# A change to a kernel

A Trainium2 kernel in Tile for eight cores. Each change is traced through the code before it is run; then its result is given, and at the end why.

## The inputs

From the reference program:

~~~python
D_MODEL = 1024
BATCH = 1
SEQ = 1024
DEPTH = 1
GRID_W = 64
CTX_LEN = 256
DA_HEADS = 4
DA_HEAD_DIM = 64
DA_V_DIM = 2 * DA_HEAD_DIM
DA_WIDTH = DA_HEADS * DA_V_DIM
HG_HEADS = 4
HG_HEAD_DIM = 128
HG_WIDTH = HG_HEADS * HG_HEAD_DIM
MIX_WIDTH = DA_WIDTH + HG_WIDTH
IN_WIDTH = 3 * DA_WIDTH + 5 * HG_WIDTH
SPLITS = (DA_WIDTH, 2 * DA_WIDTH, 3 * DA_WIDTH, 3 * DA_WIDTH + HG_WIDTH,
          3 * DA_WIDTH + 2 * HG_WIDTH, 3 * DA_WIDTH + 3 * HG_WIDTH, 3 * DA_WIDTH + 4 * HG_WIDTH)
CTX_KV_END = 3 * DA_WIDTH + 3 * HG_WIDTH
CTX_SPLITS = (DA_WIDTH, 2 * DA_WIDTH, 2 * DA_WIDTH + HG_WIDTH, 2 * DA_WIDTH + 2 * HG_WIDTH)
CHUNK = 64
Q_BLOCK = 128
N_EXPERTS = 16
CAPACITY_FACTOR = 2
EXPERT_FF = 1024
ROPE_THETA = 10000.0
NORM_EPS = 1e-6
kernel_name = "hybrid_diffattn_hgrn2_ecmoe_dit_layer"
_drawn_inputs = setup_float32
def setup_float32(seed: int = 0) -> dict:
    key = jax.random.key(0)
    ks = jax.random.split(key, 24)
    D = D_MODEL
    def nrm(k, shape, scale):
        return jax.random.normal(k, shape, jnp.float32) * scale
    return {
        "x": nrm(ks[0], (BATCH, SEQ, D), 1.0),
        "c": nrm(ks[1], (BATCH, D), 1.0),
        "ctx": nrm(ks[2], (BATCH, CTX_LEN, D), 1.0),
        "c_ctx": nrm(ks[3], (D,), 1.0),
        "w_ada": nrm(ks[4], (DEPTH, D, 6 * D), 0.5 * D ** -0.5),
        "b_ada": nrm(ks[5], (DEPTH, 6 * D), 0.02),
        "norm_pre_mix": 1.0 + nrm(ks[6], (DEPTH, D), 0.05),
        "norm_post_mix": 1.0 + nrm(ks[7], (DEPTH, D), 0.05),
        "norm_pre_ffn": 1.0 + nrm(ks[8], (DEPTH, D), 0.05),
        "norm_post_ffn": 1.0 + nrm(ks[9], (DEPTH, D), 0.05),
        "w_in": nrm(ks[10], (DEPTH, D, IN_WIDTH), D ** -0.5),
        "da_lambda_q1": nrm(ks[11], (DEPTH, DA_HEAD_DIM), 0.1),
        "da_lambda_k1": nrm(ks[12], (DEPTH, DA_HEAD_DIM), 0.1),
        "da_lambda_q2": nrm(ks[13], (DEPTH, DA_HEAD_DIM), 0.1),
        "da_lambda_k2": nrm(ks[14], (DEPTH, DA_HEAD_DIM), 0.1),
        "da_subln": 1.0 + nrm(ks[15], (DEPTH, DA_V_DIM), 0.05),
        "hg_lower_bound": nrm(ks[16], (DEPTH + 1, 2, HG_WIDTH), 0.5),
        "hg_norm": 1.0 + nrm(ks[17], (DEPTH, HG_HEAD_DIM), 0.05),
        "w_out": nrm(ks[18], (DEPTH, MIX_WIDTH, D), MIX_WIDTH ** -0.5),
        "w_router": nrm(ks[19], (DEPTH, D, N_EXPERTS), D ** -0.5),
        "w_gate": nrm(ks[20], (DEPTH, N_EXPERTS, D, EXPERT_FF), D ** -0.5),
        "w_up": nrm(ks[21], (DEPTH, N_EXPERTS, D, EXPERT_FF), D ** -0.5),
        "w_down": nrm(ks[22], (DEPTH, N_EXPERTS, EXPERT_FF, D), EXPERT_FF ** -0.5),
    }
def setup_float32(seed=0):
    import zlib
    import numpy as np
    out = dict(_drawn_inputs(seed))
    spreads = {}
    factors = {'norm_post_ffn': 3.816,
     'da_lambda_k1': 2.731,
     'da_lambda_q2': 3.598,
     'da_lambda_k2': 4.412,
     'da_subln': 2.896}
    for name, (base, spread) in spreads.items():
        noise = np.random.default_rng([zlib.crc32(name.encode()), seed]).standard_normal(out[name].shape)
        drawn = base * np.exp(spread * noise) if base else spread * noise
        out[name] = jnp.asarray(drawn.astype(out[name].dtype))
    for name, factor in factors.items():
        out[name] = (out[name] * factor).astype(out[name].dtype)
    return out
def setup_inputs():
    return {k: jnp.asarray(v).astype(jnp.bfloat16) for k, v in setup_float32(0).items()}
~~~

## The kernel

This version passes the check below. Parts that the changes do not touch are left out, as marked.

~~~python
import numpy as np
import ml_dtypes
from concourse import mybir
import concourse.bass as bass
from concourse.kernels.custom_comms.mesh import (
    tile_mesh_allgather_device,
    tile_mesh_alltoall_device,
)
dt = mybir.dt
Alu = mybir.AluOpType
AF = mybir.ActivationFunctionType
AX = mybir.AxisListType
F16, F32, BF = dt.float16, dt.float32, dt.bfloat16
RG = [list(range(8))]
# ... lines 15 to 22 left out
def _tables():
# ... lines 24 to 35 left out
    ident = np.eye(128)
# ... lines 37 to 45 left out
    c16 = np.concatenate([ident, perm, tri, iot], 1).astype(np.float16)
    return rope, ropeq, sgn2, mask, c16, ident.astype(np.float32), ident.astype(ml_dtypes.bfloat16)
def kernel(tc, ins, outs):
    nc = tc.nc
    V, A, G, T = nc.vector, nc.scalar, nc.gpsimd, nc.tensor
# ... lines 51 to 56 left out
    sgn_d = nc.inline_tensor(sgn_np, name="sgn_c")
    mask_d = nc.inline_tensor(mask_np, name="mask_c")
    c16_d = nc.inline_tensor(c16_np, name="c16_c")
    id32_d = nc.inline_tensor(id32_np, name="id32_c")
    idb_d = nc.inline_tensor(idb_np, name="idb_c")
    from contextlib import ExitStack
    with ExitStack() as st:
        P = st.enter_context(tc.sbuf_pool(name="persist", bufs=1))
        W = st.enter_context(tc.sbuf_pool(name="wts", bufs=1, side="right"))
        PS = st.enter_context(tc.psum_pool(name="ps", bufs=2))
        def big(name, dtype=F32):
            n = 1536 if dtype == F32 else 3072
            return PS.tile([128, n], dtype, name=name, tag="big")
        def small(name, dtype=F32):
            n = 512 if dtype == F32 else 1024
            return PS.tile([128, n], dtype, name=name, tag="s")
        def after(d, ev):
            tc.add_manual_dep(
                d.ins, ev.ins.name, mybir.DependencyInfo(mybir.DependencyClass.Sync, mybir.DependencyReason.DATA), reason="order"
            )
        def rsqrt(out, ss, scale, tmp):
            A.activation(tmp, ss, AF.Ln, bias=eps[:, 0:1], scale=scale)
            A.activation(out, tmp, AF.Exp, scale=-0.5)
        c16 = P.tile([128, 512], F16, name="c16")
        id32 = P.tile([128, 128], F32, name="id32")
        idb = P.tile([128, 128], BF, name="idb")
        sgn = P.tile([128, 4], F32, name="sgn")
        eps = P.tile([128, 1], F32, name="eps")
        ones16 = P.tile([128, 128], BF, name="ones16")
        rows = P.tile([84, 128], BF, name="rows")
        cols = P.tile([128, 84], F32, name="cols")
        ident, perm, tri, iot = (c16[:, i * 128 : (i + 1) * 128] for i in range(4))
        A.preload_act_table_set("natural_log_exp_and_others")
        V.memset(eps[:], EPS)
        V.memset(ones16[:], 1.0)
        phA = ExitStack()
        phI = ExitStack()
        A0 = phI.enter_context(tc.sbuf_pool(name="pI", bufs=1, side="right"))
        phX = ExitStack()
        X0 = phX.enter_context(tc.sbuf_pool(name="pX", bufs=1))
        cin = X0.tile([128, 2], BF, name="cin")
        nc.scalar.dma_start(out=cin[:, 0:1], in_=ins["c"][0, bass.ds(pid * 128, 128)].unsqueeze(1))
        nc.scalar.dma_start(out=cin[:, 1:2], in_=ins["c_ctx"][bass.ds(pid * 128, 128)].unsqueeze(1))
        xown = P.tile([128, 1024], BF, name="xown")
# ... lines 101 to 113 stand in the diff
            out=rows[82:84, :],
            in_=ins["hg_lower_bound"].rearrange("l d x -> l (d x)")[:, bass.ds(dr * 512 + hd * 128, 128)],
        )
        nc.gpsimd.dma_start(out=sgn[:], in_=sgn_d.rearrange("d p f -> p d f")[:, bass.ds(dr, 1), :].rearrange("p d f -> p (d f)"))
        junk = P.tile([128, 1024], BF, name="junk")
        wv = ins["w_in"][0].rearrange("(k p) x -> p k x", p=128)
        win = {}
        late = []
        def winload(n, off):
            win[n] = A0.tile([128, 8, 128], BF, name="w_" + n)
# ... lines 124 to 129 stand in the diff
        nc.sync.dma_start(out=id32[:], in_=id32_d[:, :])
        wr = P.tile([128, 8, 16], BF, name="wr")
        nc.sync.dma_start(out=wr[:], in_=ins["w_router"][0].rearrange("(k p) x -> p k x", p=128))
        def sigmoid_chain(dst, src, scale=-1.0):
            A.activation(dst, src, AF.Exp, scale=scale)
            V.tensor_scalar(out=dst, in0=dst, scalar1=1e18, scalar2=None, op0=Alu.min)
            A.activation(dst, dst, AF.Ln, bias=1.0)
            A.activation(dst, dst, AF.Exp, scale=-1.0)
        csg = X0.tile([128, 2], F32, name="csg")
        cs16 = A0.tile([128, 2], F16, name="cs16")
        sigmoid_chain(csg[:], cin[:])
        V.tensor_tensor(out=cs16[:], in0=csg[:], in1=cin[:], op=Alu.mult)
        ssx = P.tile([128, 2], F32, name="ssx")
        rx = P.tile([128, 2], F32, name="rx")
        rt = P.tile([128, 2], F32, name="rt")
        xro = X0.tile([128, 1024], F16, name="xro")
        xco = X0.tile([32, 1024], F16, name="xco")
        V.memset(ssx[:], 1.0)
        A.activation(junk[:], xown[:], AF.Square, accum_out=ssx[:, 0:1])
        j2 = X0.tile([32, 1024], BF, name="junk2")
        V.tensor_tensor_reduce(
            out=j2[:], in0=xcown[:], in1=xcown[:], scale=1.0, scalar=0.0, op0=Alu.mult, op1=Alu.add, accum_out=ssx[0:32, 1:2],
        )
# ... lines 153 to 161 stand in the diff
                k = h * 4 + k4
# ... lines 163 to 195 stand in the diff
            V.tensor_tensor(out=gs1[:, c], in0=gs1[:, c], in1=cols[:, 0:8], op=Alu.mult)
# ... lines 197 to 219 stand in the diff
        late.append(nc.sync.dma_start(out=wvi[:, :, 0:128], in_=wv[:, :, bass.ds(hd * 128 + 1024, 128)]))
        late.append(nc.sync.dma_start(out=wvi[:, :, 128:256], in_=wv[:, :, bass.ds(hd * 128 + 2560, 128)]))
        rope = A0.tile([128, 2, 1024], F16, name="rope")
        late.append(nc.sync.dma_start(out=rope[:], in_=rope_d[:, :, :]))
        ropeq = A0.tile([128, 2, 512], F16, name="ropeq")
        late.append(nc.sync.dma_start(out=ropeq[:], in_=ropeq_d.rearrange("d p c t -> p d c t")[:, bass.ds(dr, 1)].rearrange("p d c t -> p (d c) t")))
        late.append(winload("hq", hd * 128 + 3072))
        wa2 = W.tile([128, 8192], BF, name="wa2", tag="w_gate0")
        late.append(nc.sync.dma_start(out=wa2[:, 0:4096], in_=ins["w_ada"][0, bass.ds(pid * 128, 128), 2048:6144]))
        wg_in = A0.tile([128, 8, 512], BF, name="wg_in")
        late.append(nc.sync.dma_start(out=wg_in[:], in_=wv[:, :, 3584:4096]))
        def wload(pool, n, e_, tag=None):
            w_ = pool.tile([128, 8, 1024], BF, name=f"{n}{e_}", tag=tag or f"{n}{e_}")
            src = ins["w_out"][0] if n == "w_out" else ins[n][0, e_]
            src = src.rearrange("(k p) f -> p k f", p=128)
            for q_ in range(2):
                i_ = nc.sync.dma_start(out=w_[:, 4 * q_ : 4 * q_ + 4], in_=src[:, 4 * q_ : 4 * q_ + 4])
                late.append(i_)
            return w_
        wo = wload(W, "w_out", 0)
        for i_ in late:
            after(i_, ev)
        phX.close()
        SEG = ((0, 512), (512, 512), (1024, 256))
        H0 = phA.enter_context(tc.sbuf_pool(name="pH", bufs=1, reuse_waits="tile"))
        def mm(ps, w, lo, n, ks=range(8)):
            for k in ks:
                for o in range(0, n, 512):
                    w_ = min(512, n - o)
                    T.matmul(ps[:, o : o + w_], lhsT=w[:, k, :], rhs=hT[:, k, lo + o : lo + o + w_], start=(k == 0), stop=(k == 7))
        msk = H0.tile([128, 512], dt.uint16, name="msk")
        nc.gpsimd.dma_start(out=msk[:], in_=mask_d.rearrange("d p f -> p d f")[:, bass.ds(dr, 1), :].rearrange("p d f -> p (d f)"))
        zps, kps = big("zps"), big("kps")
        for ks in (range(4), range(4, 8)):
            mm(zps, win["f"], 0, 1280, ks)
            mm(kps, win["k"], 0, 1280, ks)
        lbc = P.tile([128, 3], F32, name="lbc")
        V.tensor_tensor(out=lbc[:, 0:1], in0=cols[:, 83:84], in1=cols[:, 82:83], op=Alu.subtract)
        A.activation(lbc[:, 0:1], lbc[:, 0:1], AF.Exp)
        V.tensor_scalar(out=lbc[:, 0:1], in0=lbc[:, 0:1], scalar1=1e18, scalar2=1.0, op0=Alu.min, op1=Alu.add)
        V.reciprocal(out=lbc[:, 0:1], in_=lbc[:, 0:1])
        V.tensor_scalar(out=lbc[:, 1:2], in0=lbc[:, 0:1], scalar1=-1.0, scalar2=1.0, op0=Alu.mult, op1=Alu.add)
        V.tensor_scalar(out=lbc[:, 2:3], in0=lbc[:, 0:1], scalar1=1.0, scalar2=-1.0, op0=Alu.mult, op1=Alu.add)
        e = H0.tile([128, 1284], F32, name="e", tag="f32", bufs=3)[:, 0:1280]
# ... lines 264 to 266 left out
        A.activation(kraw[:], kps[:, 256:1280], AF.Copy)
        V.tensor_copy(out=kT[:, 0:256], in_=kps[:, 0:256])
        lf = H0.tile([128, 1284], F32, name="lf", tag="f32", bufs=3)[:, 0:1280]
        A.activation(lf[:], e[:], AF.Ln, bias=lbc[:, 0:1], scale=lbc[:, 1:2])
        kk = H0.tile([128, 1280], F16, name="kk")
# ... lines 272 to 274 left out
        V.tensor_scalar(out=lfs[:, 2:1282], in0=lf[:], scalar1=-5.4, scalar2=sgn[:, 0:1], op0=Alu.max, op1=Alu.mult)
# ... lines 276 to 278 left out
        V.tensor_tensor_scan(out=E[:], data0=lfs[:, bass.ds(1 - dr, 1282)], data1=zero[:, 0:1].to_broadcast([128, 1282]), initial=0.0, op0=Alu.add, op1=Alu.add)
        G.tensor_scalar(out=kk[:], in0=e[:], scalar1=lbc[:, 2:3], scalar2=lbc[:, 1:2], op0=Alu.mult, op1=Alu.add)
        qps = small("qps")
        hTq = hT[:, :, 256:1280].rearrange("p k (j t) -> p k j t", t=128)
# ... lines 283 to 285 left out
        A.activation(qraw[:], qps[:, 0:512], AF.Copy)
        def rope_apply(dst, raw, cs, sn):
            pr = small("pr")
# ... lines 289 to 292 left out
            G.tensor_tensor(out=t2[:], in0=raw, in1=cs, op=Alu.mult)
            V.tensor_tensor(out=dst, in0=t1[:], in1=t2[:], op=Alu.add)
# ... lines 295 to 299 left out
        for g5 in range(2):
            pv = big("pv")
            for i in range(5):
                for k in range(8):
                    tt = g5 * 5 + i
                    T.matmul(pv[:, i * 256 : i * 256 + 256], lhsT=hT[:, k, tt * 128 : tt * 128 + 128], rhs=wvi[:, k, :], start=(k == 0), stop=(k == 7))
            A.activation(vi[:, g5 * 5 : g5 * 5 + 5, :].rearrange("p a b -> p (a b)"), pv[:, 0:1280], AF.Copy)
        hqps = big("hqps")
        mm(hqps, win["hq"], 256, 1024)
        hq = H0.tile([128, 1024], F16, name="hq")
        A.activation(hq[:], hqps[:, 0:1024], AF.Copy)
        pm2 = small("pm2")
        for ch in range(16, 48):
            T.matmul(pm2[:, ch - 16 : ch - 15], lhsT=wa2[:, (ch - 16) * 128 : (ch - 15) * 128], rhs=cs16[:, 0:1], start=True, stop=True)
        modB = A0.tile([128, 32], F32, name="modB")
        modBall = A0.tile([128, 8, 32], F32, name="modBall")
        V.tensor_copy(out=modB[:], in_=pm2[:, 0:32])
        tile_mesh_allgather_device(tc, modBall[:], modB[:], "R p f -> S p R f", replica_groups=RG)
        mB = P.tile([128, 32], F32, name="mB")
        V.tensor_reduce(out=mB[:], in_=modBall[:].rearrange("p r x -> p x r"), axis=AX.X, op=Alu.add)
        V.tensor_tensor(out=mB[:], in0=mB[:], in1=cols[:, 48:80], op=Alu.add)
        wt = {("w_gate", 0): wload(W, "w_gate", 0)}
        sg = P.tile([128, 512], F16, name="sg")
        pg = small("pg")
        for h in range(4):
            for k in range(8):
                T.matmul(pg[:, h * 128 : h * 128 + 128], lhsT=wg_in[:, k, h * 128 : h * 128 + 128], rhs=hTo[:, k, :], start=(k == 0), stop=(k == 7))
        sgt = H0.tile([128, 512], F32, name="sgt")
        sigmoid_chain(sgt[:], pg[:])
        V.scalar_tensor_tensor(out=sg[:], in0=sgt[:], scalar=cols[:, 81:82], in1=pg[:], op0=Alu.mult, op1=Alu.mult)
        lam = P.tile([128, 4], F32, name="lam")
        lt = P.tile([128, 2, 64], F32, name="lt")
        V.tensor_tensor(out=lt[:], in0=lamr[:, 0:4:2, :], in1=lamr[:, 1:4:2, :], op=Alu.mult)
        V.tensor_reduce(out=lam[:, 0:2], in_=lt[:], axis=AX.X, op=Alu.add)
        A.activation(lam[:, 0:2], lam[:, 0:2], AF.Exp)
        V.tensor_tensor(out=lam[:, 2:3], in0=lam[:, 1:2], in1=lam[:, 0:1], op=Alu.subtract)
        V.tensor_scalar(out=lam[:, 2:3], in0=lam[:, 2:3], scalar1=-0.2, scalar2=None, op0=Alu.add)
        sub8 = P.tile([128, 1], F32, name="sub8")
        V.tensor_scalar(out=sub8[:], in0=cols[:, 80:81], scalar1=0.8, scalar2=None, op0=Alu.mult)
        phI.close()
        W2 = st.enter_context(tc.sbuf_pool(name="wts2", bufs=1, side="right", reuse_waits="tile"))
        wt[("w_up", 0)] = wload(W2, "w_up", 0)
        wt[("w_down", 0)] = wload(W2, "w_down", 0)
        sda = P.tile([128, 8, 64], F16, name="sda")
        rda = P.tile([128, 8, 64], F16, name="rda")
        def attend(i):
            dg = []
            Ps = []
            for sub in range(2):
                sps = big("sps")
                r0 = 64 * sub
                for lo, n in SEG:
                    T.matmul(sps[:, lo : lo + n], lhsT=qT[r0 : r0 + 64, i * 128 : i * 128 + 128], rhs=kT[r0 : r0 + 64, lo : lo + n], start=True, stop=True)
                mx = H0.tile([128, 1], F32, name="mx", tag="mx", bufs=3)
                V.tensor_reduce(out=mx[:], in_=sps[:, 0:1280], axis=AX.X, op=Alu.max)
                nm = H0.tile([128, 1], F32, name="nm", tag="nm", bufs=3)
                V.tensor_scalar(out=nm[:], in0=mx[:], scalar1=-0.125, scalar2=None, op0=Alu.mult)
                p16 = H0.tile([128, 1280], F16, name="p16", tag="p16", bufs=4)
                sm = H0.tile([128, 1], F32, name="sm", tag="sm", bufs=4)
                A.activation(p16[:], sps[:, 0:1280], AF.Exp, bias=nm[:, 0:1], scale=0.125, accum_out=sm[:])
                V.reciprocal(out=sm[:], in_=sm[:])
                if sub == 1:
                    V.tensor_tensor(out=sm[:], in0=sm[:], in1=lam[:, 2:3], op=Alu.mult)
                d_ = H0.tile([128, 128], F16, name="dg", tag="dg", bufs=4)
                V.tensor_scalar(out=d_[:], in0=ident, scalar1=sm[:, 0:1], scalar2=None, op0=Alu.mult)
                dg.append(d_)
                Ps.append(p16)
            aT = H0.tile([128, 1280], F16, name="aT", tag="aT", bufs=2)
            for lo, n in SEG:
                aps = small("aps")
                for o in range(0, n, 128):
                    for sub in range(2):
                        T.matmul(aps[:, o : o + 128], lhsT=Ps[sub][:, lo + o : lo + o + 128], rhs=dg[sub][:], start=(sub == 0), stop=(sub == 1))
                if lo == 512:
                    V.tensor_copy(out=aT[:, lo : lo + n], in_=aps[:, 0:n])
                else:
                    A.activation(aT[:, lo : lo + n], aps[:, 0:n], AF.Copy)
# ... lines 377 to 383 stand in the diff
            A.activation(osq_[:], oda[:], AF.Square)
            pn = small("pn")
            T.matmul(pn[:], lhsT=ones16[:], rhs=osq_[:], start=True, stop=True)
            rn = H0.tile([128, 512], F32, name="rn")
            rsqrt(rn[:], pn[:], 1.0 / 128, rn[:])
            V.scalar_tensor_tensor(out=sda[:].rearrange("p a b -> p (a b)"), in0=oda[:], scalar=sub8[:, 0:1], in1=rn[:], op0=Alu.mult, op1=Alu.mult)
            tile_mesh_alltoall_device(tc, rda[:], sda[:], replica_groups=RG)
        r3 = lambda a: a.rearrange("p (n c) -> p n c", c=32)
        El = r3(E[:, 257:1281])
        prv = H0.tile([128, 32], F32, name="prv")
        end = H0.tile([128, 32], F32, name="end")
        ectx = H0.tile([128, 1], F32, name="ectx")
        gch = H0.tile([128, 32], F32, name="gch")
        kw = H0.tile([128, 1280], F16, name="kw")
        V.tensor_copy(out=prv[:], in_=E[:, bass.ds(dr * 33 + 256, 993)][:, 0:993:32])
        V.tensor_copy(out=end[:], in_=E[:, bass.ds(288 - dr * 31, 993)][:, 0:993:32])
        V.tensor_copy(out=ectx[:], in_=E[:, bass.ds(256 - dr * 255, 1)])
        x32 = H0.tile([128, 1284], F32, name="x32", tag="f32", bufs=3)[:, 0:1024]
        xw = H0.tile([128, 1280], F16, name="xw", tag="xw", bufs=2)
        A.activation(xw[:, 0:256], E[:, 1:257], AF.Exp, bias=ectx[:, 0:1], scale=-1.0)
        V.tensor_tensor(out=r3(x32[:]), in0=end[:].unsqueeze(2).to_broadcast([128, 32, 32]), in1=El, op=Alu.subtract)
        A.activation(xw[:, 256:1280], x32[:], AF.Exp)
        V.tensor_tensor(out=kw[:], in0=kk[:], in1=xw[:], op=Alu.mult)
        V.tensor_tensor(out=gch[:], in0=end[:], in1=prv[:], op=Alu.subtract)
        A.activation(gch[:], gch[:], AF.Exp)
        gct = H0.tile([128, 32], F32, name="gct")
        V.tensor_scalar(out=gct[:], in0=gch[:, ::-1], scalar1=sgn[:, 1:2], scalar2=None, op0=Alu.mult)
        V.scalar_tensor_tensor(out=gct[:], in0=gch[:], scalar=sgn[:, 2:3], in1=gct[:], op0=Alu.mult, op1=Alu.add)
        kTok = H0.tile([128, 10, 128], F16, name="kTok")
        for g in range(2):
            pk = small("pk", F16)
            for i in range(5):
                T.transpose(pk[:, i * 128 : i * 128 + 128], kw[:, (g * 5 + i) * 128 : (g * 5 + i) * 128 + 128], ident)
            V.tensor_copy(out=kTok[:, g * 5 : g * 5 + 5, :].rearrange("p a b -> p (a b)"), in_=pk[:, 0:640])
        Sall = H0.tile([128, 32, 128], F16, name="Sall")
        ps0 = small("ps0")
        for i in range(2):
            T.matmul(ps0[:, 0:128], lhsT=kTok[:, i, :], rhs=vi[:, i, 128:256], start=(i == 0), stop=(i == 1))
        V.tensor_copy(out=Sall[:, bass.ds(31 * dr, 1), :].rearrange("p a b -> p (a b)"), in_=ps0[:, 0:128])
        pdS = H0.tile([128, 8, 4, 128], F16, name="pdS")
        for g in range(2):
            for j in range(4):
                pd = small("pd")
                for i in range(4):
                    r0, tt = 32 * j, 2 + g * 4 + i
                    T.matmul(pd[:, i * 128 : i * 128 + 128], lhsT=kTok[r0 : r0 + 32, tt, :], rhs=vi[r0 : r0 + 32, tt, 128:256], start=True, stop=True, tile_position=(r0, 0))
                A.activation(pdS[:, g * 4 : g * 4 + 4, j, :], pd[:].rearrange("p (a b) -> p a b", b=128), AF.Copy)
        pdf = pdS[:].rearrange("p a b c -> p (a b) c")
        nslot = [m + dr * (31 - 2 * m) for m in range(32)]
        at = lambda t_, m: t_[:, bass.ds(nslot[m], 1), :].rearrange("p a b -> p (a b)")
        for m in range(31):
            V.scalar_tensor_tensor(out=at(Sall, m + 1), in0=at(Sall, m), scalar=gct[:, m : m + 1], in1=at(pdf, m), op0=Alu.mult, op1=Alu.add)
        qx = H0.tile([128, 1024], F16, name="qx", tag="kq")
        x32b = H0.tile([128, 1284], F32, name="x32", tag="f32", bufs=3)[:, 0:1024]
# ... lines 438 to 462 stand in the diff
        vr32 = H0.tile([32, 128], F32, name="vr32")
        vr16 = H0.tile([32, 128], F16, name="vr16")
        V.tensor_copy(out=vr32[:], in_=pvr[0:32, 0:128])
        V.tensor_copy(out=vr16[:], in_=pvr[0:32, 0:128])
        DP = st.enter_context(tc.tile_pool(name="rows_d", bufs=1, space=bass.MemoryType.DRAM))
        d32 = DP.tile([8, 128], F32, name="d32")
        d16 = DP.tile([32, 128], F16, name="d16")
        nc.gpsimd.dma_start(out=d32[:, :], in_=vr32[0:8, :])
        nc.gpsimd.dma_start(out=d16[:, :], in_=vr16[:, :])
        for i in range(4):
# ... lines 473 to 483 stand in the diff
            T.transpose(pxo[:, k * 128 : k * 128 + 128], xown[:, k * 128 : k * 128 + 128], idb[:])
        A.activation(xoT, pxo[:], AF.Copy)
        plg = small("plg")
# ... lines 487 to 497 stand in the diff
        scT = H0.tile([128, 1024], F16, name="scT")
        G.memset(scT[:], 0.0)
        for g in range(2):
            pq = small("pq")
            for i in range(4):
                b = (g * 4 + i) * 128
                T.matmul(pq[:, i * 128 : i * 128 + 128], lhsT=en[:, b : b + 128], rhs=ep[:, b : b + 128], start=True, stop=True)
            V.copy_predicated(out=scT[:, g * 512 : g * 512 + 512], mask=msk[:], data=pq[:])
        attend(2)
        attend(3)
        attend_end()
        shg = P.tile([128, 8, 128], F16, name="shg")
        rhg = P.tile([128, 8, 128], F16, name="rhg")
        for g in range(2):
            pO = small("pO")
            for i in range(4):
                blk = g * 4 + i
                T.matmul(pO[:, i * 128 : i * 128 + 128], lhsT=vi[:, 2 + blk, 128:256], rhs=scT[:, blk * 128 : blk * 128 + 128], start=True, stop=False)
                for j in range(4):
# ... lines 517 to 523 stand in the diff
        inp = lambda k: rda[:, 2 * k : 2 * k + 2, :].rearrange("p a b -> p (a b)") if k < 4 else yin[:, (k - 4) * 128 : (k - 3) * 128]
        osum = Q0.tile([128, 512], F32, name="osum")
        yin = Q0.tile([128, 512], F16, name="yin")
        osq = Q0.tile([128, 512], BF, name="osq")
        rr = Q0.tile([128, 512], F32, name="rr", tag="t4", bufs=3)
        yps = big("yps")
# ... lines 530 to 540 stand in the diff
            T.matmul(yT[:, g * 512 : g * 512 + 512], lhsT=ident, rhs=zer[:], start=True, stop=False)
        oproj(range(4))
        ev = V.tensor_tensor(
            out=osum[:].rearrange("p (a b) -> p a b", a=4), in0=rhg[:, 0:8:2, :], in1=rhg[:, 1:8:2, :], op=Alu.add
        )
        A.activation(osq[:], osum[:], AF.Square)
        V.tensor_tensor(out=osum[:], in0=osum[:], in1=sg[:], op=Alu.mult)
        pss = small("pss")
        T.matmul(pss[:], lhsT=ones16[:], rhs=osq[:], start=True, stop=True)
        rsqrt(rr[:], pss[:], 1.0 / 128, rr[:])
        V.tensor_tensor(out=yin[:], in0=rr[:], in1=osum[:], op=Alu.mult)
        oproj(range(4, 8))
        late = []
        wt[("w_gate", 1)] = wload(Q0, "w_gate", 1)
        for i_ in late:
            after(i_, ev)
        st2 = Q0.tile([128, 8], F32, name="st2")
        yT32 = Q0.tile([128, 1024], F32, name="yT32", tag="t4", bufs=3)
        A.activation(junk[:], yps[:, 0:1024], AF.Square, accum_out=st2[:, 0:1])
        yb = Q0.tile([128, 1024], F32, name="yb", tag="t4", bufs=3)
        V.tensor_tensor(out=yb[:], in0=yps[:, 0:1024], in1=bc[0][:], op=Alu.mult)
        rsqrt(st2[:, 1:2], st2[:, 0:1], 1.0 / 1024, st2[:, 2:3])
        x1 = Q0.tile([128, 1024], F32, name="x1")
        A.activation(yT32[:, 0:512], yT[:, 0:512], AF.Copy)
        A.activation(yT32[:, 512:1024], yT[:, 512:1024], AF.Copy)
        for g in range(2):
            c_ = slice(g * 512, g * 512 + 512)
            V.scalar_tensor_tensor(out=x1[:, c_], in0=yb[:, c_], scalar=st2[:, 1:2], in1=xown[:, c_], op0=Alu.mult, op1=Alu.add)
            A.activation(junk[:, c_], x1[:, c_], AF.Square, accum_out=st2[:, 3 + g : 4 + g])
        V.tensor_tensor(out=st2[:, 3:4], in0=st2[:, 3:4], in1=st2[:, 4:5], op=Alu.add)
        rsqrt(st2[:, 5:6], st2[:, 3:4], 1.0 / 1024, st2[:, 6:7])
        ply = small("ply")
        for k in range(8):
            T.matmul(ply[:, 0:16], lhsT=yT32[:, k * 128 : k * 128 + 128], rhs=wr2[:, k, :], start=(k == 0), stop=(k == 7))
        lg = Q0.tile([128, 16], F32, name="lg")
        V.scalar_tensor_tensor(out=lg[:], in0=ply[:, 0:16], scalar=st2[:, 1:2], in1=lgab[:, 0:16], op0=Alu.mult, op1=Alu.add)
        V.scalar_tensor_tensor(out=lg[:], in0=lg[:], scalar=st2[:, 5:6], in1=lgab[:, 16:32], op0=Alu.mult, op1=Alu.add)
        sm2 = Q0.tile([128, 4], F32, name="sm2")
        V.tensor_reduce(out=sm2[:, 0:1], in_=lg[:], axis=AX.X, op=Alu.max, negate=True)
        aff = Q0.tile([128, 16], F32, name="aff")
        exp_i = A.activation(aff[:], lg[:], AF.Exp, bias=sm2[:, 0:1], accum_out=sm2[:, 1:2])
# ... lines 582 to 595 stand in the diff
        mk = Q0.tile([128, 8, 2], F16, name="mk")
        naf = Q0.tile([128, 8, 2], F32, name="naf")
        V.tensor_scalar(out=naf[:], in0=afm[:], scalar1=-(1.0 + 2.0**-23), scalar2=-1e-37, op0=Alu.mult, op1=Alu.add)
        for e_ in range(2):
            abc = Q0.tile([128, 1024], F32, name="abc", tag="t4", bufs=3)
            for g in range(2):
                pb = small("pbr")
                for k4 in range(4):
                    T.transpose(pb[:, k4 * 128 : k4 * 128 + 128], afm[:, g * 4 + k4, e_ : e_ + 1].to_broadcast([128, 128]), id32[:])
                if g:
                    V.tensor_copy(out=abc[:, g * 512 : g * 512 + 512], in_=pb[:])
                else:
                    A.activation(abc[:, g * 512 : g * 512 + 512], pb[:], AF.Copy)
            Gs = []
            for t_ in range(8):
                G_ = Q0.tile([128, NV * 128], BF, name="G_", tag="G_", bufs=12)
                ev2 = V.tensor_scalar(out=G_[:], in0=abc[:, 0 : NV * 128], scalar1=afm[:, t_, e_ : e_ + 1], scalar2=None, op0=Alu.is_lt)
                Gs.append(G_)
            for t_ in range(NV, 8):
                A.activation(junk[:], abc[:], AF.Sign, bias=naf[:, t_, e_ : e_ + 1], accum_out=rk[:, t_, e_ : e_ + 1])
            prk = small("prk")
            for t_ in range(NV):
                for u_ in range(8):
                    T.matmul(prk[:, t_ : t_ + 1], lhsT=Gs[u_][:, t_ * 128 : t_ * 128 + 128], rhs=ones16[:, 0:1], start=(u_ == 0), stop=(u_ == 7))
            V.tensor_scalar(out=mk[:, 0:NV, e_], in0=prk[:, 0:NV], scalar1=128.0, scalar2=None, op0=Alu.is_lt)
            V.tensor_scalar(out=mk[:, NV:8, e_], in0=rk[:, NV:8, e_], scalar1=-768.0, scalar2=None, op0=Alu.is_lt)
            if e_ == 0:
                late = []
                wt[("w_up", 1)] = wload(Q0, "w_up", 1)
                wt[("w_down", 1)] = wload(W, "w_down", 1, tag="w_out0")
                for i_ in late:
                    after(i_, ev2)
        one16 = Q0.tile([128, 128], F16, name="one16")
        V.memset(one16[:], 1.0)
        pp = small("pp")
        T.matmul(pp[:, 0:16], lhsT=tri, rhs=mk[:].rearrange("p a b -> p (a b)"), start=True, stop=False)
        for t_ in range(7):
            n = 7 - t_
            T.matmul(
                pp[:, 2 * (t_ + 1) : 16], lhsT=one16[:], rhs=mk[:, t_ : t_ + 1, :].to_broadcast([128, n, 2]), start=False, stop=(t_ == 6),
            )
        sl = Q0.tile([128, 8, 2], F32, name="sl")
        V.tensor_tensor(out=sl[:].rearrange("p a b -> p (a b)"), in0=pp[:, 0:16], in1=mk[:].rearrange("p a b -> p (a b)"), op=Alu.mult)
        V.tensor_scalar(out=sl[:], in0=sl[:], scalar1=-1.0, scalar2=None, op0=Alu.add)
# ... lines 640 to 644 left out
        for k2 in range(4):
            pxi = small("pxi")
# ... lines 647 to 652 left out
            else:
                A.activation(xinT[:, k2 * 2 : k2 * 2 + 2].rearrange("p a b -> p (a b)"), pxi[:], AF.Copy)
# ... lines 655 to 672 left out
        def turn(e_):
            ph = small("ph", BF)
# ... lines 675 to 677 left out
        def scat_w(e_):
            pw = small("pw", BF)
            for t_ in range(8):
                T.transpose(pw[:, t_ * 128 : t_ * 128 + 128], oh[:, t_, e_], idb[:])
            A.activation(owT[:, e_], pw[:], AF.Copy)
        def down(py, e_, g):
# ... lines 684 to 689 left out
            else:
                A.activation(o_, py[:, 0:512], AF.Copy, scale=asl[:, 0:1])
        def scatter(g):
            for t_ in range(8):
                pf_ = small("pf_")
# ... lines 695 to 698 left out
                else:
                    A.activation(fs[g][:, t_], pf_[:], AF.Copy)
            tile_mesh_alltoall_device(tc, fr[g][:], fs[g][:], replica_groups=RG, stream=2 + g)
# ... lines 702 to 705 left out
        V.tensor_copy(out=afb[:], in_=afm[:])
        pa = small("pa")
# ... lines 708 to 710 left out
        V.tensor_copy(out=asl[:], in_=pa[:, 0:2])
# ... lines 712 to 714 left out
        with tc.issue_after(silu_i.ins):
            A.preload_act_table_set("natural_log_exp_and_others")
        py = [big("py0"), None]
# ... lines 718 to 720 left out
        py[1] = big("py1")
# ... lines 722 to 731 left out
        V.tensor_tensor(out=st3[:, 2:3], in0=st3[:, 0:1], in1=st3[:, 1:2], op=Alu.add)
        rsqrt(st3[:, 3:4], st3[:, 2:3], 1.0 / 1024, st3[:, 4:5])
        of = Q0.tile([128, 1024], BF, name="of")
        for g in range(2):
            c_ = slice(g * 512, g * 512 + 512)
            fo = Q0.tile([128, 512], F32, name="fo", tag="t4", bufs=3)
            V.scalar_tensor_tensor(out=fo[:], in0=pz[:, c_], scalar=st3[:, 3:4], in1=bc[3][:, c_], op0=Alu.mult, op1=Alu.mult)
            V.tensor_tensor(out=of[:, c_], in0=fo[:], in1=x1[:, c_], op=Alu.add)
            oa = (Q0, W)[g].tile([128, 8, 512], BF, name=f"oa{g}", tag=("h2a", "w_out0")[g])
            tile_mesh_allgather_device(tc, oa[:], of[:, c_], "R p f -> S p R f", replica_groups=RG, stream=4 + g)
            nc.sync.dma_start(out=outs[0][0].rearrange("(r p) f -> p r f", p=128)[:, :, c_], in_=oa[:])
~~~

## The check

Each version is built for the chip and then run in the instruction-level simulator with its race detector on. The run must end, and the outputs must be finite and agree with the reference within bounds. A version can fail by a data race, a semaphore race, a deadlock, NaN or inf, wrong values, a read of memory that it has not written, or a refusal by the build. The simulator fills memory that was never written with NaN and refuses most reads of bytes that still belong to an earlier tile. Tile gives a tile its slot at its first write; tiles of one tag take their slots in the order in which the code first writes them, while other ready work may be reordered; a deadlock over slots is found when the kernel is built.

## Change 1, to the kernel above

~~~diff
--- before.py
+++ after.py
@@ -101,13 +101,10 @@
         nc.sync.dma_start(out=xown[:], in_=ins["x"][0, bass.ds(pid * 128, 128), :])
         xcown = X0.tile([32, 1024], BF, name="xcown")
         nc.sync.dma_start(out=xcown[:], in_=ins["ctx"][0, bass.ds(pid * 32, 32), :])
+        nc.sync.dma_start(out=c16[:], in_=c16_d[:, :])
         wa = X0.tile([128, 2048], BF, name="wa")
         nc.sync.dma_start(out=wa[:], in_=ins["w_ada"][0, bass.ds(pid * 128, 128), 0:2048])
-        nc.sync.dma_start(out=c16[:], in_=c16_d[:, :])
         nc.gpsimd.dma_start(out=idb[:], in_=idb_d[:, :])
-        nc.sync.dma_start(out=rows[32:80, :], in_=ins["b_ada"][0].rearrange("(m x) -> m x", x=128))
-        for i, n in enumerate(("norm_pre_mix", "norm_post_mix", "norm_pre_ffn", "norm_post_ffn")):
-            nc.sync.dma_start(out=rows[8 * i : 8 * i + 8, :], in_=ins[n][0].rearrange("(k c) -> k c", c=128))
         nc.gpsimd.dma_start(out=rows[80:81, :], in_=ins["da_subln"][:, :])
         nc.gpsimd.dma_start(out=rows[81:82, :], in_=ins["hg_norm"][:, :])
         nc.gpsimd.dma_start(
@@ -124,6 +121,9 @@
             return nc.sync.dma_start(out=win[n][:], in_=wv[:, :, bass.ds(off, 128)])
         winload("f", dr * 512 + (hd * 128 + 1536))
         winload("k", hd * 128 + 512)
+        nc.sync.dma_start(out=rows[32:80, :], in_=ins["b_ada"][0].rearrange("(m x) -> m x", x=128))
+        for i, n in enumerate(("norm_pre_mix", "norm_post_mix", "norm_pre_ffn", "norm_post_ffn")):
+            nc.sync.dma_start(out=rows[8 * i : 8 * i + 8, :], in_=ins[n][0].rearrange("(k c) -> k c", c=128))
         lamr = A0.tile([128, 4, 64], BF, name="lamr")
         for i, n in enumerate(("da_lambda_q1", "da_lambda_k1", "da_lambda_q2", "da_lambda_k2")):
             nc.sync.dma_start(out=lamr[:, i, :], in_=ins[n][0:1, :].to_broadcast([128, 64]))
@@ -153,9 +153,12 @@
         rsqrt(rx[:], ssx[:], 1.0 / 1024, rt[:])
         V.tensor_scalar(out=xro[:], in0=xown[:], scalar1=rx[:, 0:1], scalar2=None, op0=Alu.mult)
         V.tensor_scalar(out=xco[:], in0=xcown[:], scalar1=rx[0:32, 1:2], scalar2=None, op0=Alu.mult)
-        mine = [X0.tile([128, 4, 160], F16, name=f"mine{h}") for h in range(2)]
-        recv = [X0.tile([128, 8, 4, 160], F16, name=f"recv{h}") for h in range(2)]
-        pts = []
+        mine32 = [X0.tile([128, 320 + 32 * (1 - h)], F32, name=f"mine{h}") for h in range(2)]
+        mine = [m_[:, 0:320].bitcast(F16) for m_ in mine32]
+        recv32 = [X0.tile([128, 8, 320 + 32 * (1 - h)], F32, name=f"recv{h}") for h in range(2)]
+        recv = [m_[:, :, 0:320].bitcast(F16) for m_ in recv32]
+        def ag_x(h, stream):
+            tile_mesh_allgather_device(tc, recv32[h][:], mine32[h][:], "R p f -> S p R f", replica_groups=RG, stream=stream)
         for h in range(2):
             pt = small("pt", F16)
             for k4 in range(4):
@@ -163,33 +166,25 @@
                 T.transpose(pt[:, k4 * 160 : k4 * 160 + 128], xro[:, k * 128 : k * 128 + 128], ident)
                 T.transpose(pt[:, k4 * 160 + 128 : k4 * 160 + 160], xco[:, k * 128 : k * 128 + 128], ident[0:32, 0:32])
             if h == 0:
-                V.tensor_copy(out=mine[h][:].rearrange("p a b -> p (a b)"), in_=pt[:, 0:640])
+                V.tensor_copy(out=mine[h], in_=pt[:, 0:640])
+                pm = small("pm")
+                for ch in range(16):
+                    T.matmul(pm[:, 2 * ch : 2 * ch + 2], lhsT=wa[:, ch * 128 : ch * 128 + 128], rhs=cs16[:], start=True, stop=True)
+                V.tensor_copy(out=mine32[0][:, 320:352], in_=pm[:, 0:32])
+                ag_x(0, 1)
             else:
-                A.activation(mine[h][:].rearrange("p a b -> p (a b)"), pt[:, 0:640], AF.Copy)
+                A.activation(mine[h], pt[:, 0:640], AF.Copy)
+                ag_x(1, None)
         pc = small("pc", BF)
         T.transpose(pc[:, 0:84], rows[:, :], idb[0:84, 0:84])
         V.tensor_copy(out=cols[:], in_=pc[:, 0:84])
-        modA = X0.tile([128, 32], F32, name="modA")
-        modAall = X0.tile([128, 8, 32], F32, name="modAall")
-        pm = small("pm")
-        for ch in range(16):
-            T.matmul(pm[:, 2 * ch : 2 * ch + 2], lhsT=wa[:, ch * 128 : ch * 128 + 128], rhs=cs16[:], start=True, stop=True)
-        V.tensor_copy(out=modA[:], in_=pm[:, 0:32])
-        def ag_x(h, stream):
-            tile_mesh_allgather_device(
-                tc, recv[h][:].rearrange("p r a b -> p r (a b)"), mine[h][:].rearrange("p a b -> p (a b)"), "R p f -> S p R f",
-                replica_groups=RG, stream=stream,
-            )
-        ag_x(0, 1)
-        tile_mesh_allgather_device(tc, modAall[:], modA[:], "R p f -> S p R f", replica_groups=RG)
-        ag_x(1, None)
         warm = big("warm")
         for i in range(14):
-            T.matmul(warm[:, 0:512], lhsT=ident, rhs=mine[1][:].rearrange("p a b -> p (a b)")[:, 0:512], start=True, stop=True)
+            T.matmul(warm[:, 0:512], lhsT=ident, rhs=mine[1][:, 0:512], start=True, stop=True)
         mA = P.tile([128, 16, 2], F32, name="mA")
         gs1 = P.tile([128, 2, 8], F32, name="gs1")
         sh1 = P.tile([128, 2, 8], F32, name="sh1")
-        V.tensor_reduce(out=mA[:].rearrange("p a b -> p (a b)"), in_=modAall[:].rearrange("p r x -> p x r"), axis=AX.X, op=Alu.add)
+        V.tensor_reduce(out=mA[:].rearrange("p a b -> p (a b)"), in_=recv32[0][:, :, 320:352].rearrange("p r x -> p x r"), axis=AX.X, op=Alu.add)
         for c in range(2):
             V.tensor_tensor(out=sh1[:, c], in0=mA[:, 0:8, c], in1=cols[:, 32:40], op=Alu.add)
             V.scalar_tensor_tensor(out=gs1[:, c], in0=mA[:, 8:16, c], scalar=1.0, in1=cols[:, 40:48], op0=Alu.add, op1=Alu.add)
@@ -197,23 +192,23 @@
         hT = A0.tile([128, 8, 1280], F16, name="hT")
         ev = None
         for k in range(8):
-            src = recv[k // 4][:, :, k % 4, :]
+            src = recv[k // 4][:, :, (k % 4) * 160 : (k % 4) * 160 + 160]
             dst = hT[:, k, 256:1280].rearrange("p (r t) -> p r t", t=128)
-            if k % 2 == 0:
+            G.tensor_scalar(
+                out=hT[:, k, 0:256].rearrange("p (r t) -> p r t", t=32), in0=src[:, :, 128:160], scalar1=gs1[:, 1, k : k + 1],
+                scalar2=sh1[:, 1, k : k + 1], op0=Alu.mult, op1=Alu.add,
+            )
+            if k % 4 != 1:
                 i_ = V.tensor_scalar(
                     out=dst, in0=src[:, :, 0:128], scalar1=gs1[:, 0, k : k + 1], scalar2=sh1[:, 0, k : k + 1], op0=Alu.mult, op1=Alu.add,
                 )
                 ev = ev or i_
             else:
                 A.activation(dst, src[:, :, 0:128], AF.Identity, bias=sh1[:, 0, k : k + 1], scale=gs1[:, 0, k : k + 1])
-            V.tensor_scalar(
-                out=hT[:, k, 0:256].rearrange("p (r t) -> p r t", t=32), in0=src[:, :, 128:160], scalar1=gs1[:, 1, k : k + 1],
-                scalar2=sh1[:, 1, k : k + 1], op0=Alu.mult, op1=Alu.add,
-            )
         hTo = A0.tile([128, 8, 128], F16, name="hTo")
         for k in range(8):
             G.tensor_scalar(
-                out=hTo[:, k], in0=mine[k // 4][:, k % 4, 0:128], scalar1=gs1[:, 0, k : k + 1], scalar2=sh1[:, 0, k : k + 1], op0=Alu.mult, op1=Alu.add,
+                out=hTo[:, k], in0=mine[k // 4][:, (k % 4) * 160 : (k % 4) * 160 + 128], scalar1=gs1[:, 0, k : k + 1], scalar2=sh1[:, 0, k : k + 1], op0=Alu.mult, op1=Alu.add,
             )
         late.append(winload("q", hd * 128))
         wvi = A0.tile([128, 8, 256], BF, name="wvi")
@@ -377,7 +372,7 @@
             po = small("po")
             for kt in range(10):
                 T.matmul(po[:, 0:128], lhsT=vi[:, kt, 0:128], rhs=aT[:, kt * 128 : kt * 128 + 128], start=(kt == 0), stop=(kt == 9))
-            V.tensor_copy(out=oda[:, i * 128 : i * 128 + 128], in_=po[:, 0:128])
+            A.activation(oda[:, i * 128 : i * 128 + 128], po[:, 0:128], AF.Copy)
         oda = H0.tile([128, 512], F16, name="oda", tag="qo")
         def attend_end():
             osq_ = H0.tile([128, 512], BF, name="osq_")
@@ -438,25 +433,25 @@
         G.tensor_tensor(out=r3(x32b[:]), in0=El, in1=prv[:].unsqueeze(2).to_broadcast([128, 32, 32]), op=Alu.subtract)
         xq = H0.tile([128, 1280], F16, name="xw", tag="xw", bufs=2)
         A.activation(xq[:, 0:1024], x32b[:], AF.Exp)
-        V.tensor_tensor(out=qx[:], in0=hq[:], in1=xq[:, 0:1024], op=Alu.mult)
+        G.tensor_tensor(out=qx[:], in0=hq[:], in1=xq[:, 0:1024], op=Alu.mult)
         x32c = H0.tile([128, 1284], F32, name="x32", tag="f32", bufs=3)[:, 0:1024]
         G.tensor_tensor(out=r3(x32c[:]), in0=El, in1=El[:, :, 16:17].to_broadcast([128, 32, 32]), op=Alu.subtract)
         ep = H0.tile([128, 1024], BF, name="ep")
         en = H0.tile([128, 1024], BF, name="en")
         ep32 = H0.tile([128, 1284], F32, name="ep32", tag="f32", bufs=3)[:, 0:1024]
         A.activation(ep32[:], x32c[:], AF.Exp)
-        V.tensor_tensor(out=ep[:], in0=hq[:], in1=ep32[:], op=Alu.mult)
+        G.tensor_tensor(out=ep[:], in0=hq[:], in1=ep32[:], op=Alu.mult)
         en32 = H0.tile([128, 1284], F32, name="en32", tag="f32", bufs=3)[:, 0:1024]
         A.activation(en32[:], x32c[:], AF.Exp, scale=-1.0)
-        V.tensor_tensor(out=en[:], in0=kk[:, 256:1280], in1=en32[:], op=Alu.mult)
+        G.tensor_tensor(out=en[:], in0=kk[:, 256:1280], in1=en32[:], op=Alu.mult)
         attend(0)
         attend(1)
         vec = P.tile([128, 4, 8], F32, name="vec")
-        V.tensor_tensor(out=vec[:, 0], in0=mB[:, 0:8], in1=cols[:, 8:16], op=Alu.mult)
-        V.tensor_scalar(out=vec[:, 1], in0=mB[:, 16:24], scalar1=1.0, scalar2=None, op0=Alu.add)
-        V.tensor_tensor(out=vec[:, 1], in0=vec[:, 1], in1=cols[:, 16:24], op=Alu.mult)
-        V.tensor_copy(out=vec[:, 2], in_=mB[:, 8:16])
-        V.tensor_tensor(out=vec[:, 3], in0=mB[:, 24:32], in1=cols[:, 24:32], op=Alu.mult)
+        G.tensor_tensor(out=vec[:, 0], in0=mB[:, 0:8], in1=cols[:, 8:16], op=Alu.mult)
+        G.tensor_scalar(out=vec[:, 1], in0=mB[:, 16:24], scalar1=1.0, scalar2=None, op0=Alu.add)
+        G.tensor_tensor(out=vec[:, 1], in0=vec[:, 1], in1=cols[:, 16:24], op=Alu.mult)
+        G.tensor_copy(out=vec[:, 2], in_=mB[:, 8:16])
+        G.tensor_tensor(out=vec[:, 3], in0=mB[:, 24:32], in1=cols[:, 24:32], op=Alu.mult)
         bc = [P.tile([128, 1024], F32 if i == 0 else F16, name=f"bc{i}") for i in range(4)]
         pvr = small("pvr")
         T.transpose(pvr[0:32, 0:128], vec[:].rearrange("p a b -> p (a b)"), id32[:])
@@ -473,11 +468,11 @@
             src = d32[:, :] if i == 0 else d16[8 * i : 8 * i + 8, :]
             nc.sync.dma_start(out=bc[i][:], in_=src.rearrange("a b -> (a b)").unsqueeze(0).to_broadcast([128, 1024]))
         wr32 = H0.tile([128, 8, 16], F32, name="wr32")
-        V.tensor_copy(out=wr32[:], in_=wr[:])
+        G.tensor_copy(out=wr32[:], in_=wr[:])
         wr1 = H0.tile([128, 8, 16], F32, name="wr1")
-        V.tensor_tensor(out=wr1[:], in0=wr32[:], in1=vec[:, 1].unsqueeze(2).to_broadcast([128, 8, 16]), op=Alu.mult)
+        G.tensor_tensor(out=wr1[:], in0=wr32[:], in1=vec[:, 1].unsqueeze(2).to_broadcast([128, 8, 16]), op=Alu.mult)
         wr2 = P.tile([128, 8, 16], F32, name="wr2")
-        V.tensor_tensor(out=wr2[:], in0=wr1[:], in1=vec[:, 0].unsqueeze(2).to_broadcast([128, 8, 16]), op=Alu.mult)
+        G.tensor_tensor(out=wr2[:], in0=wr1[:], in1=vec[:, 0].unsqueeze(2).to_broadcast([128, 8, 16]), op=Alu.mult)
         xoT = H0.tile([128, 1284], F32, name="xoT", tag="f32", bufs=3)[:, 0:1024]
         pxo = small("pxo", BF)
         for k in range(8):
@@ -487,11 +482,11 @@
         for k in range(8):
             T.matmul(plg[:, 0:16], lhsT=xoT[:, k * 128 : k * 128 + 128], rhs=wr1[:, k, :], start=(k == 0), stop=(k == 7))
         wsh = H0.tile([128, 8, 16], F32, name="wsh")
-        V.tensor_tensor(out=wsh[:], in0=wr32[:], in1=vec[:, 2].unsqueeze(2).to_broadcast([128, 8, 16]), op=Alu.mult)
+        G.tensor_tensor(out=wsh[:], in0=wr32[:], in1=vec[:, 2].unsqueeze(2).to_broadcast([128, 8, 16]), op=Alu.mult)
         wsr = H0.tile([128, 16], F32, name="wsr")
         V.tensor_reduce(out=wsr[:], in_=wsh[:].rearrange("p k x -> p x k"), axis=AX.X, op=Alu.add)
         one32 = H0.tile([128, 128], F32, name="one32")
-        V.memset(one32[:], 1.0)
+        G.memset(one32[:], 1.0)
         T.matmul(plg[:, 16:32], lhsT=one32[:], rhs=wsr[:], start=True, stop=True)
         lgab = P.tile([128, 32], F32, name="lgab")
         V.tensor_copy(out=lgab[:], in_=plg[:, 0:32])
@@ -517,7 +512,7 @@
                     c_ = i * 128 + j * 32
                     T.matmul(pO[:, c_ : c_ + 32], lhsT=Sall[:, blk * 4 + j, :], rhs=qx[:, blk * 128 + j * 32 : blk * 128 + j * 32 + 32], start=False, stop=(j == 3))
             (V.tensor_copy if g else (lambda out, in_: A.activation(out, in_, AF.Copy)))(out=shg[:, g * 4 : g * 4 + 4].rearrange("p a b -> p (a b)"), in_=pO[:])
-        tile_mesh_alltoall_device(tc, rhg[:], shg[:], replica_groups=RG)
+        tile_mesh_alltoall_device(tc, rhg[:], shg[:], replica_groups=RG, stream=1)
         phA.close()
         Q0 = st.enter_context(tc.sbuf_pool(name="pB", bufs=1, reuse_waits="tile"))
         wts = lambda e_: [wt[(n, e_)] for n in ("w_gate", "w_up", "w_down")]
@@ -530,11 +525,11 @@
         yT = big("yT")
         def oproj(ks):
             for k in ks:
+                for g in range(2):
+                    T.matmul(yps[:, g * 512 : g * 512 + 512], lhsT=inp(k), rhs=wo[:, k, g * 512 : g * 512 + 512], start=(k == 0), stop=(k == 7))
+            for k in ks:
                 for d in range(8):
                     T.matmul(yT[:, d * 128 : d * 128 + 128], lhsT=wo[:, k, d * 128 : d * 128 + 128], rhs=inp(k), start=False, stop=(k == 7 and d % 4 == 3))
-            for k in ks:
-                for g in range(2):
-                    T.matmul(yps[:, g * 512 : g * 512 + 512], lhsT=inp(k), rhs=wo[:, k, g * 512 : g * 512 + 512], start=(k == 0), stop=(k == 7))
         zer = Q0.tile([128, 512], F16, name="zer")
         V.memset(zer[:], 0.0)
         for g in range(2):
@@ -582,14 +577,15 @@
         with tc.issue_after(exp_i.ins):
             A.preload_act_table_set("silu_and_others")
         V.reciprocal(out=sm2[:, 2:3], in_=sm2[:, 1:2])
-        V.tensor_scalar(out=aff[:], in0=aff[:], scalar1=sm2[:, 2:3], scalar2=None, op0=Alu.mult)
+        aff_i = V.tensor_scalar(out=aff[:], in0=aff[:], scalar1=sm2[:, 2:3], scalar2=None, op0=Alu.mult)
         afm = Q0.tile([128, 8, 2], F32, name="afm")
         h2f = Q0.tile([128, 1024], F16, name="h2f", tag="t4", bufs=3)
         h2 = Q0.tile([128, 1024], BF, name="h2")
-        V.scalar_tensor_tensor(out=h2f[:], in0=x1[:], scalar=st2[:, 5:6], in1=bc[1][:], op0=Alu.mult, op1=Alu.mult)
-        V.tensor_tensor(out=h2[:], in0=h2f[:], in1=bc[2][:], op=Alu.add)
         h2a = Q0.tile([128, 8, 1024], BF, name="h2a")
         tile_mesh_alltoall_device(tc, afm[:], aff[:].rearrange("p (s e) -> p s e", e=2), replica_groups=RG)
+        with tc.issue_after(aff_i.ins):
+            V.scalar_tensor_tensor(out=h2f[:], in0=x1[:], scalar=st2[:, 5:6], in1=bc[1][:], op0=Alu.mult, op1=Alu.mult)
+            V.tensor_tensor(out=h2[:], in0=h2f[:], in1=bc[2][:], op=Alu.add)
         tile_mesh_allgather_device(tc, h2a[:], h2[:], "R p f -> S p R f", replica_groups=RG, stream=1)
         NV = 5
         rk = Q0.tile([128, 8, 2], F32, name="rk")
~~~

### Trace

1. The hunks, in order.
   - `c16` load moves ahead of `wa`. The `b_ada` and four norm loads into `rows` move after `winload("k", ...)`.
   - `mine`/`recv` become F32 tiles with F16 bitcast views. `modA`/`modAall` vanish: `pm` goes into columns 320:352 of `mine32[0]`, and one gather replaces two. The order on tag "s" changes.
   - The `hT` context columns move to `G`; k = 1 and 5 alone stay on `A` for the main columns. `hTo` indices are flattened.
   - `oda` copy moves from `V` to `A`. `qx`, `ep`, `en`, `vec`, `wr32`, `wr1`, `wr2`, `wsh` and `one32` move to `G`.
   - The `rhg` all-to-all gets `stream=1`. `oproj` runs the `yps` loop before the `yT` loop.
   - `h2f`/`h2` are traced after the `afm` all-to-all, inside `issue_after(aff_i.ins)`.

2. Are all 84 partitions of `rows` still written before `T.transpose(pc[:, 0:84], rows[:, :], ...)`? The norms write 8·0..8·3+7 = 0..31, `b_ada` writes 32..79, `da_subln` 80, `hg_norm` 81, `hg_lower_bound` 82..83. All of these precede the transpose in code order, and Tile makes it wait for each. The `c16` load precedes every use of `ident`. Nothing is lost by the moves.

3. Shapes of the new views. For h = 0, `320 + 32 * (1 - h)` is 352 F32; `[:, 0:320].bitcast(F16)` is 640 F16, equal to the old 4·160. For h = 1 the tile is 320 F32 and the view spans all of it. `recv32[0]` is [128, 8, 352]; its view is [128, 8, 640] with a row step of 704 F16, and the innermost run is contiguous, so changing the element size is well formed. For k = 0 the slice is 0:160, for k = 5 (5 % 4 = 1) 160:320, for k = 7 480:640; each holds 128 main and 32 context columns, matching the transposes at `k4 * 160` and `k4 * 160 + 128`.

4. Space in `pX`, per partition: `mine` grows 128 B and `recv` grows 8·32·4 = 1024 B; `modA` (128 B) and `modAall` (1024 B) go. The sum is unchanged.

5. Is every byte of `mine32[0]` written before it is sent? `V.tensor_copy(out=mine[h], ...)` writes 0:320, and `V.tensor_copy(out=mine32[0][:, 320:352], in_=pm[:, 0:32])` writes the rest; both stand before `ag_x(0, 1)`. For h = 1 the `A.activation` fills 320 F32 before `ag_x(1, None)`. The gather's operand covers the tile, so the overlap gives the dependency. Could pairs of F16 read as F32 look like NaN? An F32 exponent of all ones needs the upper F16 to have its five exponent bits set, so only a nonfinite F16 would; the data are normalised values.

6. Does the reduce still see the right thing? `recv32[0][:, :, 320:352].rearrange("p r x -> p x r")` is 32 by 8, reduced over ranks into 32 values, `mA` being 16·2. `pm` column `2 * ch + c` matches `mA[:, ch, c]`. This agrees with the old `modAall`.

7. Tag "s" with two slots. First writes: `pt`(0), `pm`, `pt`(1), `pc`. `pm` takes the second slot; `pt`(1) takes the first once the `mine[0]` copy is done; `pc` takes the second once `pm` is copied. `pm` waits on `wa` and `cs16`, which depend on neither `pt`(1) nor any gather. Each wait points backward. Each `pm` matmul is alone on its two columns with start and stop, so no sum is cleared by a neighbour.

8. `hT` on `G`: inputs are SBUF (`recv`, `gs1`, `sh1`), output SBUF. Writes 0:256 and 256:1280 of every k are disjoint and complete. `ev = ev or i_` picks k = 0, on `V`; the `late` transfers wait for it, and k = 0 needs only gather 0, issued earlier. No late buffer feeds k = 0, so no cycle arises. `hTo` reads `(k % 4) * 160` through +128, the own columns. `warm` reads `mine[1][:, 0:512]`, written.

9. Can `G` legally take its new work? The Trainium skill states that GpSimd cannot touch PSUM. `hq`, `xq`, `ep32`, `kk`, `en32`, `mB`, `cols`, `wr`, `vec` and `wr32` are SBUF; `vec`'s reader `pvr` is written by `T`, and `pvr` copies stay on `V`. `oda` from `po` goes to `A`, which may read PSUM. The skill also warns that successive Pool instructions are no barrier between cores; here each partition reads only its own partition, and Tile inserts the waits. The chain `vec[:, 1]` add then multiply is tracked.

10. Tag "f32", three slots: `x32`, `x32b`, `x32c`, `ep32`, `en32`, `xoT`. `ep32` needs `x32` free, `en32` needs `x32b`, `xoT` needs `x32c`, whose last reader is the `en32` exponential. Moving the readers to `G` leaves those releases reachable: `qx` needs `xq`, from `x32b`; `ep` needs `ep32`. No reader waits for a later tile.

11. `oproj`: the `zer` matmuls still come first and write `yT` with start, so `yT`'s later `start=False` adds onto zero. `yps` at k = 0 starts each of its two 512-column banks once, and k = 7 stops. `yps` and `yT` are separate "big" slots with three banks each, so the order swap clears nothing. In the second call, `oproj(range(4, 8))`, all `yps` matmuls stand before the `yT` ones, still k ascending per output.

12. Streams. Stream 1 now carries gather 0, `rhg`, then `h2a`; the default carries gather 1, `modB`, `rda`, `afm`. Could `rhg` meet another stream-1 collective? Gather 0 is consumed by `hT` long before `shg` is formed, and `h2` depends through `x1`, `yps` and `yin` on `rhg`. Data flow orders all three. A stream with mixed kinds already existed on the default stream. The library's internals are left out; no printed line conflicts.

13. `issue_after(aff_i.ins)` adds `V`-order edges from `aff_i` to `h2f` and `h2`. `aff_i` depends on `lg` and `sm2`, not on `h2f`, so no cycle. `h2` is written before the `h2a` gather is traced. Tag "t4": `rr`, `yT32`, `yb`, `h2f`, then `abc`; `h2f` reuses `rr`'s slot, whose readers end at `yin`. Order remains the same as in code.

14. Weighing: no step reached a fault. The riskiest access is the reduce over `recv32[0][:, :, 320:352]` beside the bitcast views; it is closed by the `pm` copy into `mine32[0][:, 320:352]` ahead of `ag_x(0, 1)`. The residual doubt lies in the library's handling of `stream=1` for `rhg`. The forecast is a pass.

Verdict before the run: it passes the check (chance of passing: 83 in 100).

### Result

The version passed the check.

## Why change 1 passed

A near version produced NaN or inf:

~~~text
concourse.bass_interp.WorkerFailure: Worker process crashed during simulation: 1 (exit code 1), 3 (exit code 1), 4 (exit code 1), 5 (exit code 1), 6 (exit code 1), 7 (exit code 1), 8 (exit code 1)
Worker 1 raised bass_rust.NonfiniteError: mine0_180 has 115 nan elements, 0.12761896306818182%
(The other workers' errors are in this exception's `raised`, and on stderr.)
~~~

From that version to this one:

~~~diff
--- before.py
+++ after.py
@@ -154,8 +154,10 @@
         V.tensor_scalar(out=xro[:], in0=xown[:], scalar1=rx[:, 0:1], scalar2=None, op0=Alu.mult)
         V.tensor_scalar(out=xco[:], in0=xcown[:], scalar1=rx[0:32, 1:2], scalar2=None, op0=Alu.mult)
-        mine = [X0.tile([128, 640 + 64 * (1 - h)], F16, name=f"mine{h}") for h in range(2)]
-        recv = [X0.tile([128, 8, 640 + 64 * (1 - h)], F16, name=f"recv{h}") for h in range(2)]
+        mine32 = [X0.tile([128, 320 + 32 * (1 - h)], F32, name=f"mine{h}") for h in range(2)]
+        mine = [m_[:, 0:320].bitcast(F16) for m_ in mine32]
+        recv32 = [X0.tile([128, 8, 320 + 32 * (1 - h)], F32, name=f"recv{h}") for h in range(2)]
+        recv = [m_[:, :, 0:320].bitcast(F16) for m_ in recv32]
         def ag_x(h, stream):
-            tile_mesh_allgather_device(tc, recv[h][:], mine[h][:], "R p f -> S p R f", replica_groups=RG, stream=stream)
+            tile_mesh_allgather_device(tc, recv32[h][:], mine32[h][:], "R p f -> S p R f", replica_groups=RG, stream=stream)
         for h in range(2):
             pt = small("pt", F16)
@@ -165,12 +167,12 @@
                 T.transpose(pt[:, k4 * 160 + 128 : k4 * 160 + 160], xco[:, k * 128 : k * 128 + 128], ident[0:32, 0:32])
             if h == 0:
-                V.tensor_copy(out=mine[h][:, 0:640], in_=pt[:, 0:640])
+                V.tensor_copy(out=mine[h], in_=pt[:, 0:640])
                 pm = small("pm")
                 for ch in range(16):
                     T.matmul(pm[:, 2 * ch : 2 * ch + 2], lhsT=wa[:, ch * 128 : ch * 128 + 128], rhs=cs16[:], start=True, stop=True)
-                V.tensor_copy(out=mine[0][:, 640:704].bitcast(F32), in_=pm[:, 0:32])
+                V.tensor_copy(out=mine32[0][:, 320:352], in_=pm[:, 0:32])
                 ag_x(0, 1)
             else:
-                A.activation(mine[h][:], pt[:, 0:640], AF.Copy)
+                A.activation(mine[h], pt[:, 0:640], AF.Copy)
                 ag_x(1, None)
         pc = small("pc", BF)
@@ -183,5 +185,5 @@
         gs1 = P.tile([128, 2, 8], F32, name="gs1")
         sh1 = P.tile([128, 2, 8], F32, name="sh1")
-        V.tensor_reduce(out=mA[:].rearrange("p a b -> p (a b)"), in_=recv[0][:, :, 640:704].bitcast(F32).rearrange("p r x -> p x r"), axis=AX.X, op=Alu.add)
+        V.tensor_reduce(out=mA[:].rearrange("p a b -> p (a b)"), in_=recv32[0][:, :, 320:352].rearrange("p r x -> p x r"), axis=AX.X, op=Alu.add)
         for c in range(2):
             V.tensor_tensor(out=sh1[:, c], in0=mA[:, 0:8, c], in1=cols[:, 32:40], op=Alu.add)
~~~

The packed tile was the riskiest place. In each partition `mine32[0]` holds 640 F16 activations and, in columns 320:352, 32 F32 sums copied from `pm`. The type of the view through which an instruction or a transfer reads it, here the gather's operand, decides how its bytes are judged.

The near version declared the tile F16 and wrote the sums through `mine[0][:, 640:704].bitcast(F32)`. The message, "mine0_180 has 115 nan elements, 0.12761896306818182%", counts over 128·704 = 90112 F16 elements, the whole tile. The message does not name the columns, but only the low halves of the sums can be meant. The activations are finite, as the passing run shows, and an upper half has all five F16 exponent bits set only where the F32 sum is at least 2^121 in size. The low halves are 128·32 = 4096 values whose bits are nearly arbitrary, so about 1 in 32 has all five exponent bits set, about 128 in all.

`mine32 = [X0.tile([128, 320 + 32 * (1 - h)], F32, ...)]` keeps it right. The gather reads `mine32[h][:]`, an F32 view, so there the sums are judged as the F32 they are, and each F16 pair is judged as one F32. That F32 is nonfinite only if eight exponent bits are ones, which include all five exponent bits of the upper F16; a finite F16 never has that.

The deciding rule, that the near version's tile is tested for NaN as F16, is read from the message's percentage, which fits 90112 elements. In each version the tile's declared type is also the type of the gather's operand, so the runs do not tell which of the two the checker uses. The bytes gathered are the same in both versions, so the near failure comes from the checker's reading of the bits; no chip run was made.

The trace in hindsight. The forecast was right. Step 5 decided it: it asked whether F16 pairs read as F32 could look like NaN, and closed that correctly. It never tried the reverse reading, which is the near version's fault.

Step 8 is false at "k = 0 needs only gather 0": `sh1` and `gs1` also read `cols`, made from `rows`; those loads are not in `late`, so no cycle follows.

Step 13 is false at "`rr`, `yT32`, `yb`, `h2f`": the first write of `yb` precedes that of `yT32`, so the order is `rr`, `yb`, `yT32`, `h2f`. `h2f` still follows `rr`.

Step 10's list of tag "f32" is incomplete: `e`, `lf` and `lfs` carry the tag too and are written before `x32`. The releases that the step names still hold.

Step 12 rested on the library's unprinted internals; the pass settles the `stream=1` doubt of step 14 for the simulator only.

To carry over. When two element types are packed into one tile to share a collective, check the bits of each part in the type of every view through which they are read: F32 values read through an F16 view can read as NaN, while finite F16 pairs read through an F32 view cannot.
